# A change to a kernel

A Trainium2 kernel in raw Bass. Each change is traced through the code before it is run; then its result is given, and at the end why.

## The inputs

From the reference program:

~~~python
D_MODEL = 1024
BATCH = 1
SEQ = 256
DEPTH = 2
GRID_W = 64
Q_BLOCK = 128
HEAD_DIM = 64
ROPE_THETA = 10000.0
EPS = 1e-6
NEG_INF = -1e30
A_HEADS = 8
A_KV_HEADS = 2
B_HEADS = 8
B_BRANCHES = ((128, 1), (512, 4), (2048, 16))
NUM_BUCKETS = 32
REL_MAX_DISTANCE = 1024
C_HEADS = 16
C_Q_RANK = 256
C_KV_RANK = 128
C_NOPE_DIM = 64
C_ROPE_DIM = 32
C_V_DIM = 64
D_FF = 4 * D_MODEL
A_Q_W = A_HEADS * HEAD_DIM
A_KV_W = A_KV_HEADS * HEAD_DIM
B_W = B_HEADS * HEAD_DIM
AB_IN_W = A_Q_W + 2 * A_KV_W + 3 * B_W
AB_OUT_IN = A_Q_W + B_W
C_DOWN_W = C_Q_RANK + C_KV_RANK + C_ROPE_DIM
C_QK_DIM = C_NOPE_DIM + C_ROPE_DIM
C_OUT_IN = C_HEADS * C_V_DIM
N_EVEN = (DEPTH + 1) // 2
N_ODD = DEPTH // 2
N_MIXERS = 4
RMS_EPS = 1e-6
D_FF_2 = ((8 * D_MODEL // 3 + 255) // 256) * 256
DA_HEAD_DIM = 64
DA_HEADS = D_MODEL // (2 * DA_HEAD_DIM)
DA_QBLOCK = 128
RT_HEADS = 4
RT_KEY_DIM = D_MODEL // RT_HEADS
RT_VAL_DIM = 2 * RT_KEY_DIM
RT_CHUNK = 128
SG_WIDTH = 3 * D_MODEL
SG_GROUPS = 8
def setup_inputs(seed=0):
    out = dict(first_inputs(seed))
    for name, value in second_inputs(seed + 1).items():
        if name != "x":
            out[name + "_2"] = value
    return out
def setup_inputs(seed=0):
    import zlib
    import numpy as np
    out = dict(_drawn_inputs(seed))
    spreads = {}
    factors = {'norm_mix_g': 4.603,
     'a_q_norm_g': 8.0,
     'a_k_norm_g': 8.0,
     'c_q_norm_g': 8.0,
     'c_kv_norm_g': 4.633,
     'ffn1_norm_2': 3.913,
     'ffn2_norm_2': 5.488,
     'da_q_gain_2': 7.313,
     'da_k_gain_2': 7.709,
     'da_subln_2': 10.739,
     'rt_subln_2': 58.045}
    for name, (base, spread) in spreads.items():
        noise = np.random.default_rng([zlib.crc32(name.encode()), seed]).standard_normal(out[name].shape)
        drawn = base * np.exp(spread * noise) if base else spread * noise
        out[name] = __import__('jax').numpy.asarray(drawn.astype(out[name].dtype))
    for name, factor in factors.items():
        out[name] = (out[name] * factor).astype(out[name].dtype)
    return out
~~~

## The kernel

This version passes the check below. Parts that the changes do not touch are left out, as marked.

~~~python
from contextlib import ExitStack
import math
import numpy as np
import concourse.bass as bass
from concourse import mybir
F32 = mybir.dt.float32
F32R = mybir.dt.float32r
BF16 = mybir.dt.bfloat16
ALU = mybir.AluOpType
ACT = mybir.ActivationFunctionType
AX_X = mybir.AxisListType.X
P = 128
T = 256
TB = T // P
D = 1024
KC = D // P
SLAB = 2048
IN_W = SLAB // KC
# ... lines 19 to 21 left out
EPS = 1e-6
WARM = 12
FINAL_Q = 4
HD = 64
A_HEADS, B_HEADS, C_HEADS, DA_HEADS, RT_HEADS = 8, 8, 16, 8, 4
C_NOPE, C_ROPE, C_RANK = 64, 32, 256
C_QK = C_NOPE + C_ROPE
RT_DV = 512
D_FF = 4096
# ... lines 31 to 36 left out
MLP_G = D_FF // IN_W
SWI_G = D_FF2 // IN_W
STAGES = [
    ("ab_in", 9), ("ab_out", 4), ("mlp0", 2 * MLP_G),
    ("c_in", 5), ("c_out", 4), ("mlp1", 2 * MLP_G),
    ("swi0", 3 * SWI_G), ("da_in", 12), ("da_out", 4), ("swi1", 3 * SWI_G),
    ("swi2", 3 * SWI_G), ("rt_in", 24), ("rt_out", 8), ("swi3", 3 * SWI_G),
]
FIRST = {}
_n = 0
for _name, _count in STAGES:
# ... lines 48 to 54 stand in the diff
_n = 0
_m = 0
# ... lines 57 to 64 stand in the diff
    if _name[:3] in ("mlp", "swi"):
        FED[_name] = _n
        _n += MLP_G if _name[:3] == "mlp" else SWI_G
SUMS = {}
SIDES = {}
ACTED = {}
_n = 0
_k = 0
_m = 0
for _name, _count in STAGES:
    if _name[:3] in ("mlp", "swi"):
        SUMS[_name] = _n
        SIDES[_name] = _k
        ACTED[_name] = _m
        _n += MLP_G if _name[:3] == "mlp" else 3 * SWI_G
# ... lines 80 to 87 left out
G_AQ, G_AK, G_CQ, G_CKV, G_DQ, G_DK, G_SUB, G_RT = 0, 1, 2, 4, 5, 6, 7, 8
# ... lines 89 to 91 left out
def program(nc, weights, x, gains, columns, consts, rel_bias, lam, rope_gain, scratch, out):
    with ExitStack() as ctx:
        def sb(name, shape, dt=F32):
            return ctx.enter_context(nc.sbuf_tensor(name, shape, dt))
# ... lines 96 to 100 left out
        h = sb("h", [P, TB, D])
        xn = sb("xn", [P, TB * D])
        xhl = sb("xhl", [P, 2, KC, T], F32R)
        xh, xl = xhl[:, 0, :, :], xhl[:, 1, :, :]
        hid = sb("hid", [P, 3, 2 * T])
        hidh = sb("hidh", [P, 3, 2, T], F32R)
        hidl = sb("hidl", [P, 3, 2, T], F32R)
        big = sb("big", [P, 40 * T])
        gain = sb("gain", [P, D])
        mats = sb("mats", [P, 5 * P])
        tabs = sb("tabs", [P, 2048])
        cols = sb("cols", [P, G_ALL])
# ... lines 113 to 118 stand in the diff
        half_sum = sb("half_sum", [P, 1])
        mean_eps = sb("mean_eps", [P, 2, TB])
        scale_out = sb("scale_out", [P, 2, TB])
        eps_raw = sb("eps_raw", [P, TB])
        std = sb("std", [P, TB])
        rstd = sb("rstd", [P, TB])
# ... lines 125 to 142 left out
        gain_loaded = sem("gain_loaded")
# ... lines 144 to 149 left out
        h_ready = sem("h_ready")
        sum_ready = sem("sum_ready")
        half_ready = sem("half_ready")
        std_ready = sem("std_ready")
        rstd_ready = sem("rstd_ready")
        xn_ready = sem("xn_ready")
# ... lines 156 to 160 left out
        def S(name):
            if name not in SEMS:
                SEMS[name] = sem(name)
            return SEMS[name]
        def W(part, n, k, lo, hi, width=IN_W):
# ... lines 166 to 181 left out
        def split_high(act, m, i=None):
            act.wait_ge(raw_loaded[m % RAW], after(16 * (m // RAW + 1), i, 16))
            if m >= SPLIT:
                act.wait_ge(slab_used, after(m - SPLIT + 1, i, RAW))
            nc.scalar.copy(whi[:, m % SPLIT, :], raw[:, m % RAW, :]).then_inc(hi_ready, 1)
        def split_low(dve, m, i=None):
            dve.wait_ge(hi_ready, after(m + 1, i, RAW))
            nc.vector.tensor_tensor(wlo[:, m % SPLIT, :], raw[:, m % RAW, :],
                                    whi[:, m % SPLIT, :].bitcast(F32),
                                    ALU.subtract).then_inc(lo_ready, 1)
# ... lines 192 to 195 left out
        def project_features(n, bank, blocks=(0, 1)):
# ... lines 197 to 202 left out
        def project_wide(n, banks, blocks=(0, 1)):
# ... lines 204 to 215 left out
        def project_tokens(n, bank, lo=0, hi=IN_W, blocks=range(TB)):
            w = hi - lo
            for t in blocks:
                for k in range(KC):
                    mm = three(bank[:, t * w:(t + 1) * w],
                               xh[:, k, t * P:(t + 1) * P], xl[:, k, t * P:(t + 1) * P],
                               W(whi, n, k, lo, hi), W(wlo, n, k, lo, hi), k == 0, k == KC - 1)
            return mm
        def project_out(n, fh, fl, first=False, last=False, blocks=range(TB), halves=range(2)):
            for t in blocks:
                for k in range(OUT_K):
                    for half in halves:
                        sl = slice(half * 512, half * 512 + 512)
                        mm = three(accs[:, 2 * t + half, :],
                                   fh(k)[:, t * P:(t + 1) * P], fl(k)[:, t * P:(t + 1) * P],
                                   W(whi, n, k, sl.start, sl.stop, D),
                                   W(wlo, n, k, sl.start, sl.stop, D),
                                   first and k == 0, last and k == OUT_K - 1)
            return mm
# ... lines 235 to 262 stand in the diff
        def first_tokens(pe, n, q, bank):
            def part(t, first, low):
                for k in range(first, first + 4):
                    dst = bank[:, t * T:(t + 1) * T]
                    if low:
                        mm = nc.tensor.matmul(dst, xl[:, k, t * P:(t + 1) * P], W(whi, n, k, 0, T), start=False,
                                              stop=k == KC - 1)
                    else:
                        nc.tensor.matmul(dst, xh[:, k, t * P:(t + 1) * P], W(whi, n, k, 0, T), start=k == 0,
                                         stop=False)
                        nc.tensor.matmul(dst, xh[:, k, t * P:(t + 1) * P], W(wlo, n, k, 0, T), start=False,
# ... lines 274 to 324 left out
        def first_wide(pe, n, q):
# ... lines 326 to 342 left out
            turn_part(pe, q, 3)
# ... lines 344 to 348 left out
            part(4, True).then_inc(slab_used, 1)
            pe.wait_ge(lo_ready, n + 2)
            project_wide(n + 1, in_banks(1)).then_inc(slab_used, 1)
        def in_banks(second):
# ... lines 353 to 369 stand in the diff
                f = (b // 2) * D + (4 * (b % 2) + c) * P
                mm = nc.tensor.transpose(up[b][:, c * P:(c + 1) * P], xn[:, f:f + P], ident)
            mm.then_inc(turned, 1)
        def turn_block(pe, q, t):
            for b in (2 * t, 2 * t + 1):
                turn_part(pe, q, b)
# ... lines 376 to 391 stand in the diff
                act.wait_ge(turned, 4 * q + b + 1)
                c = 4 * (b % 2)
                nc.scalar.copy(xh[:, c:c + 4, t * P:(t + 1) * P],
                               up[b][:, :].rearrange("p (c n) -> p c n", c=4)).then_inc(xh_ready, 1)
        def bring_table(function):
            nc.scalar.activation(table_sb[:, :], eps[:, :], function)
# ... lines 398 to 425 stand in the diff
                first_high(act, 1)
                split_high(act, n + 1)
                for t in range(TB):
                    act.wait_ge(x_loaded[t], 16)
                act.sem_inc(h_ready, len(PIECES))
                for p in range(len(PIECES)):
                    square_piece(act, s, p)
                return
            else:
                square_piece(act, s, 0)
                square_piece(act, s, 1)
# ... lines 437 to 459 stand in the diff
            t, lo, hi = PIECES[p]
            if q == 0:
                dve.wait_ge(x_loaded[t], 16)
            else:
                dve.wait_ge(h_ready, tick(s, p))
            wait_gain(dve, q)
            nc.vector.tensor_tensor(xn[:, t * D + lo:t * D + hi], h[:, t, lo:hi], gain[:, lo:hi],
                                    ALU.mult).then_inc(xn_ready, 1)
        def half_bias(dve, s):
            dve.wait_ge(sum_ready, tick(s, 1))
            nc.vector.tensor_scalar(half_sum[:, :], ssq[:, 1:2], 1.0 / D, EPS, ALU.mult, ALU.add
                                    ).then_inc(half_ready, 1)
        def raw_stats(dve, s):
            half_bias(dve, s)
            dve.wait_ge(sum_ready, tick(s, 2))
            nc.vector.tensor_scalar(mean_eps[:, s % 2, 0:1], ssq[:, 0:1], 1.0 / D, EPS, ALU.mult, ALU.add
                                    ).then_inc(half_ready, 1)
# ... lines 477 to 482 stand in the diff
                nc.vector.reciprocal(rstd[:, :], std[:, :]).then_inc(rstd_ready, 1)
                dve.wait_ge(rstd_ready, ROOTS[s] + 1)
                nc.vector.tensor_scalar(scale_out[:, s % 2, :], rstd[:, :], 0.5, None, ALU.mult
                                        ).then_inc(S("scale_ready"), 1)
            else:
                dve.wait_ge(half_ready, STATS[s] + 3)
                nc.vector.reciprocal(scale_out[:, s % 2, :], mean_eps[:, s % 2, :]).then_inc(S("scale_ready"), 1)
        def take_low(dve, q, parts):
            for b in parts:
                t = b // 2
                dve.wait_ge(xh_ready, 4 * q + b + 1)
                c = 4 * (b % 2)
                nc.vector.tensor_tensor(xl[:, c:c + 4, t * P:(t + 1) * P],
                                        up[b][:, :].rearrange("p (c n) -> p c n", c=4),
# ... lines 497 to 540 stand in the diff
                first_low(dve, 0)
                take_low(dve, q, (2,))
                first_low(dve, 1)
            else:
                gain_piece(dve, q, s, 1)
                take_low(dve, q, (0, 1))
                add_piece(dve, u, 2, n, factor)
                gain_piece(dve, q, s, 2)
                take_low(dve, q, (2,))
            if q in TOKEN_Q:
                split_low(dve, n + 1)
                take_low(dve, q, (3,))
            else:
# ... lines 554 to 560 stand in the diff
                return
            version = u if u < 4 else u + 1
            t, lo, hi = PIECES[p]
            if p == 0:
                dve.wait_ge(h_ready, tick(version, 2))
            if p < 2:
                dve.wait_ge(acc_ready, 2 * u + p + 1)
            else:
                dve.wait_ge(slab_used, n)
            if u in SCALED:
                dve.wait_ge(S("scale_ready"), SCALES.index(SCALED[u]) + 1)
                factor = scale_out[:, SCALED[u] % 2, t:t + 1]
            nc.vector.scalar_tensor_tensor(
                h[:, t, lo:hi], accs[:, 2 * t + lo // 512:2 * t + hi // 512, :].rearrange("p a n -> p (a n)"),
                factor, h[:, t, lo:hi], ALU.mult, ALU.add).then_inc(h_ready, 1)
# ... lines 576 to 609 left out
        def run_feed_tensor(pe, name, kind, q, q_next):
# ... lines 611 to 625 left out
            pe.wait_ge(S("feed_hidden_low"), FED[name] + g)
            last_slabs(pe, order[-2][3], hidden(g - 1), hidden(g), q_next,
                       ready=lambda: pe.wait_ge(S("feed_hidden_low"), FED[name] + g + 1))
        def spread_rows(pe, name):
            pe.wait_ge(rstd_ready, ROOTS[FEED_NORM[name]] + 1)
# ... lines 631 to 633 left out
        def feed_tensor(pe, name, kind, s, i, per):
# ... lines 635 to 643 left out
            else:
                pe.wait_ge(S("feed_hidden_low"), after(FED[name] + g + 1, i, per))
                project_out(n, lambda k: hidh[:, g % per, k, :], lambda k: hidl[:, g % per, k, :],
                            first=g == 0 and i is None).then_inc(slab_used, 1)
        def ahead(n, name, kind, left):
            count = 2 * MLP_G if kind == "mlp" else 3 * SWI_G
            return n + 2 < SLABS and n < FIRST[name] + count - left
        def flat2(ap):
            return ap.rearrange("p (a n) -> p a n", a=2)
        def feed_scalar(act, name, kind, s, i, per):
            what, g, j, n = s
            if ahead(n, name, kind, 1):
                split_high(act, n + 2, i)
            if what == "out":
                return
# ... lines 659 to 664 stand in the diff
                nc.scalar.copy(flat2(slot), sum_parts(g == 1)[0 if begin else 1]).then_inc(S("feed_side"), 1)
            elif j == 0:
                act.wait_ge(slab_used, after(n + 1, i, RAW))
                nc.scalar.copy(flat2(slot), sum_parts(0)[0 if begin else 1]).then_inc(S("feed_side"), 1)
# ... lines 669 to 673 left out
            if j == (kind != "mlp"):
                act.wait_ge(S("feed_hidden"), after(FED[name] + g + 1, i, per))
                nc.scalar.copy(hidh[:, g % per, :, :].rearrange("p a n -> p (a n)"), slot
                               ).then_inc(S("feed_hidden_high"), 1)
        def feed_vector(dve, name, kind, s, i, per):
            what, g, j, n = s
            if ahead(n, name, kind, 2):
                split_low(dve, n + 2, i)
            if what == "out":
                return
            slot = hid[:, g % per, :]
# ... lines 685 to 690 stand in the diff
                else:
                    nc.vector.tensor_tensor(flat2(part), sum_parts(second)[0], flat2(part), ALU.add
                                            ).then_inc(S("feed_sum"), 1)
            if kind == "mlp":
# ... lines 695 to 714 left out
                nc.vector.tensor_tensor(slot, slot, side, ALU.mult).then_inc(S("feed_hidden"), 1)
            dve.wait_ge(S("feed_hidden_high"), after(FED[name] + g + 1, i, per))
            nc.vector.tensor_tensor(hidl[:, g % per, :, :].rearrange("p a n -> p (a n)"), slot,
                                    hidh[:, g % per, :, :].rearrange("p a n -> p (a n)").bitcast(F32),
# ... lines 719 to 725 stand in the diff
        va = big[:, 13 * T:14 * T].rearrange("p (t n) -> p t n", t=TB)
        vb = big[:, 14 * T:18 * T].rearrange("p (t n) -> p t n", t=TB)
        toep = big[:, 18 * T:18 * T + B_HEADS * WIN].rearrange("p (h n) -> p h n", h=B_HEADS)
        def half(u):
            return slice(64 * (u % 2), 64 * (u % 2) + 64)
        qc, kc, qr_c = area(0, 8), area(8, 8), area(16, 4)
        kr_c, kr_cos = big[:, 20 * T:21 * T], big[:, 21 * T:22 * T]
        q_cos = area(22, 2)
        vc = big[:, 32 * T:40 * T].rearrange("p (t n) -> p t n", t=TB)
        n_ab = FIRST["ab_in"]
        n_abo = FIRST["ab_out"]
# ... lines 737 to 769 left out
        def ab_tensor(pe):
# ... lines 771 to 850 left out
            pe.wait_ge(rstd_ready, ROOTS[0] + 1)
# ... lines 852 to 880 left out
            out_piece(0, blocks=(1,)).then_inc(slab_used, 1)
# ... lines 882 to 891 left out
            out_piece(1, blocks=(1,), halves=(1,)).then_inc(slab_used, 1)
# ... lines 893 to 896 left out
        def ab_scalar(act):
            def high(s):
                split_high(act, n_ab + s)
            def square(i):
# ... lines 901 to 904 left out
                nc.scalar.activation(tok_view(square_tok, kind), kind_bank(kind), ACT.Square).then_inc(S("ab_sq"), 1)
# ... lines 906 to 913 left out
            def take(i):
                act.wait_ge(S("ab_turned"), i + 1)
                dst = ka[:, 0, :] if i == 0 else qa[:, 2 * i - 2:2 * i, :].rearrange("p c n -> p (c n)")
                nc.scalar.copy(dst, accs[:, 3, 0:T if i == 0 else 2 * T]).then_inc(S("ab_taken"), 1)
            def v_copy(s, dst, lo):
                act.wait_ge(slab_used, n_ab + s + 1)
                act.wait_ge(rstd_ready, ROOTS[0] + 1)
                for t in range(TB):
                    ins = nc.scalar.activation(dst[:, t, :], ab_bank(s)[:, t * T + lo:(t + 1) * T], ACT.Copy,
                                               scale=rstd[:, t:t + 1])
                ins.then_inc(S("ab_v"), 1)
            def exps(u):
# ... lines 926 to 928 left out
                for b in range(TB):
                    dst = prob4[:, u % 4, b * T:(b + 1) * T]
                    src = dst if u >= A_HEADS else head_bank(u)[:, b * T:(b + 1) * T]
                    nc.scalar.activation(dst, src, ACT.Exp, bias=nmx[:, u % 4, b:b + 1], scale=HD ** -0.5,
                                         accum_out=den[:, u % 4, b:b + 1]).then_inc(S("att_exp"), 1)
            def turned_copy(u):
# ... lines 935 to 937 left out
                nc.scalar.copy(hid[:, u % 2, :], turn_bank[:, :]).then_inc(S("att_turned_copy"), 1)
# ... lines 939 to 975 left out
        def ab_vector(dve):
            def low(s):
                split_low(dve, n_ab + s)
            def sums(i):
# ... lines 980 to 982 left out
                nc.vector.tensor_reduce(sums8[:, i % 2, 0:TB * g],
                                        square_tok[:, 0:TB * g * HD].rearrange("p (g n) -> p g n", n=HD),
                                        AX_X, ALU.add).then_inc(S("ab_sums"), 1)
            def normed(i):
# ... lines 987 to 989 left out
                nc.vector.reciprocal(rstd8[:, i % 2, 0:TB * g], std8[:, i % 2, 0:TB * g]).then_inc(S("ab_rstd"), 1)
                dve.wait_ge(S("ab_rstd"), i + 1)
                unit = by_head(tok_view(unit_tok, kind))
                scale = rstd8[:, i % 2, 0:TB * g].rearrange("p (t h) -> p t h", t=TB).unsqueeze(3).broadcast_to(
                    [P, TB, g, HD])
                nc.vector.tensor_tensor(unit, by_head(kind_bank(kind)), scale, ALU.mult).then_inc(S("ab_normed"), 1)
            def roped(i):
# ... lines 997 to 1000 left out
                unit, cross, dst = (by_head(tok_view(tile, kind)) for tile in (unit_tok, cross_tok, roped_tok))
# ... lines 1002 to 1006 left out
                nc.vector.tensor_tensor(dst, unit, cos, ALU.mult).then_inc(S("ab_turns"), 1)
                h2 = HD // 2
                for lo in (0, h2):
                    nc.vector.tensor_tensor(cross[:, :, :, lo:lo + h2], unit[:, :, :, h2 - lo:HD - lo],
                                            sin[:, :, :, lo:lo + h2], ALU.mult).then_inc(S("ab_turns"), 1)
                dve.wait_ge(S("ab_turns"), 3 * (i + 1))
                flat, flat_cross = roped_tok[:, 0:TB * w], cross_tok[:, 0:TB * w]
                nc.vector.tensor_tensor(flat, flat, flat_cross, ALU.add).then_inc(S("ab_roped"), 1)
            def plain(i):
                s = (3, 4, 6, 7)[i]
                at = 2 * (i >= 2)
                dst = (qb, kb_)[i % 2][:, at:at + 2, :]
# ... lines 1019 to 1041 left out
            def back(u):
                dve.wait_ge(S("att_exp"), TB * (u + 1))
                nc.vector.reciprocal(rden[:, u % 4, :], den[:, u % 4, :]).then_inc(S("att_rden"), 1)
# ... lines 1045 to 1055 left out
            dve.wait_ge(half_ready, STATS[0] + 3)
# ... lines 1057 to 1090 left out
        def table_vector(dve):
            dve.wait_ge(S("rel_table"), 1)
            nc.vector.scalar_tensor_tensor(tab_sb[:, :], up[3][:, :], 8.0, cnt_sb[:, :],
                                           ALU.mult, ALU.add).then_inc(S("rel_sum"), 1)
# ... lines 1095 to 1110 left out
        def c_tensor(pe):
# ... lines 1112 to 1179 left out
            project_tokens(n_c + 1, accs[:, 1, :], blocks=(1,)).then_inc(slab_used, 1)
# ... lines 1181 to 1185 left out
            down_turn(up[1], xn[:, 2 * T:4 * T]).then_inc(S("c_turned"), 1)
# ... lines 1187 to 1264 left out
        def c_scalar(act):
            def gained(dst, src, column):
                return nc.scalar.activation(dst, src, ACT.Copy, scale=cols[:, column:column + 1])
            def root(i):
                act.wait_ge(S("c_sq"), i + 1)
                for t in range(TB):
                    ins = nc.scalar.activation(std8[:, i, t:t + 1], c_sums[:, i, t:t + 1], ACT.Sqrt,
                                               bias=eps_ab[:, t:t + 1], scale=1.0 / (C_RANK if i else P))
# ... lines 1273 to 1278 left out
            def exps(u):
# ... lines 1280 to 1282 left out
                for b in range(TB):
                    nc.scalar.activation(prob4[:, u % 4, b * T:(b + 1) * T], head_bank(u)[:, b * T:(b + 1) * T],
                                         ACT.Exp, bias=nmx[:, u % 4, b:b + 1], scale=scale_c[:, b:b + 1],
                                         accum_out=den[:, u % 4, b:b + 1]).then_inc(S("att_exp"), 1)
            def turned_copy(u):
                act.wait_ge(S("att_turned"), C_BASE + u + 1)
                act.wait_ge(S("att_o"), C_BASE + u - 1)
                nc.scalar.copy(hid[:, u % 2, :], turn_bank[:, :]).then_inc(S("att_turned_copy"), 1)
# ... lines 1291 to 1303 left out
            for t in range(TB):
                ins = nc.scalar.activation(c_junk[:, t * P:(t + 1) * P], accs[:, 1, t * T:t * T + P], ACT.Square,
                                           accum_out=c_sums[:, 0, t:t + 1])
# ... lines 1307 to 1312 left out
            for t in range(TB):
                ins = nc.scalar.activation(xn[:, (5 + 2 * t) * T:(6 + 2 * t) * T], cq_tok[:, t * T:(t + 1) * T], ACT.Square,
                                           accum_out=c_sums[:, 1, t:t + 1])
# ... lines 1316 to 1396 left out
        def c_vector(dve):
# ... lines 1398 to 1417 left out
            def back(u):
                dve.wait_ge(S("att_exp"), TB * (C_BASE + u + 1))
                nc.vector.reciprocal(rden[:, u % 4, :], den[:, u % 4, :]).then_inc(S("att_rden"), 1)
# ... lines 1421 to 1430 left out
            dve.wait_ge(half_ready, STATS[2] + 3)
# ... lines 1432 to 1441 left out
            nc.vector.reciprocal(rstd8[:, 0, 0:TB], std8[:, 0, 0:TB]).then_inc(S("c_rstd"), 1)
# ... lines 1443 to 1457 left out
            nc.vector.tensor_tensor(kr_c, kr_cos, sub_o[:, T:2 * T], ALU.add).then_inc(S("c_krope"), 1)
            query_rope(0, up[2])
            dve.wait_ge(S("c_std"), 2)
            nc.vector.reciprocal(rstd8[:, 1, 0:TB], std8[:, 1, 0:TB]).then_inc(S("c_rstd"), 1)
# ... lines 1462 to 1560 left out
        def da_tensor(pe):
# ... lines 1562 to 1669 left out
            project_out(n_do, *o_features(0), first=True, blocks=(0,)).then_inc(slab_used, 1)
# ... lines 1671 to 1678 left out
            project_out(n_do + 1, *o_features(1), blocks=(1,), halves=(1,)).then_inc(slab_used, 1)
# ... lines 1680 to 1686 left out
        def da_scalar(act):
            def high(s):
                split_high(act, n_d + s)
            def v_copy(p):
# ... lines 1691 to 1694 left out
                act.wait_ge(rstd_ready, ROOTS[6] + 1)
                for t in range(TB):
                    ins = nc.scalar.activation(vd[:, p % 2, t, :], da_bank(s)[:, t * T:(t + 1) * T], ACT.Copy,
                                               scale=rstd[:, t:t + 1])
                ins.then_inc(S("d_v"), 1)
            def square(kind, p):
# ... lines 1701 to 1704 left out
                nc.scalar.activation(sq_tok[:, i % 2, :], da_bank(s), ACT.Square).then_inc(S("d_sq"), 1)
            def root(kind, p):
                i = qk(kind, p)
                act.wait_ge(S("d_sums"), i + 1)
                act.wait_ge(S("scale_ready"), SCALES.index("eps") + 1)
# ... lines 1710 to 1713 left out
            def take(kind, p):
                act.wait_ge(S("d_qk_turned"), qk(kind, p) + 1)
                g = G_DQ if kind == "q" else G_DK
                nc.scalar.activation(qkd[kind][:, 2 * (p % 2):2 * (p % 2) + 2, :].rearrange("p c n -> p (c n)"),
                                     qk_bank[kind], ACT.Copy, scale=cols[:, g:g + 1]).then_inc(S("d_taken"), 1)
            def exps(u):
                act.wait_ge(S("d_neg_max"), u + 1)
                for m in range(2):
                    for b in range(TB):
                        piece = probd[:, u % 2, m, span(b)]
                        at = 2 * (u % 2) + m
                        nc.scalar.activation(piece, piece, ACT.Exp, bias=nmx[:, at, b:b + 1], scale=HD ** -0.5,
                                             accum_out=den[:, at, b:b + 1]).then_inc(S("d_exp"), 1)
# ... lines 1727 to 1731 left out
            def o_square(r):
                act.wait_ge(S("d_values"), 2 * r + 2)
                nc.scalar.activation(oq_tok, o_bank[:, :], ACT.Square).then_inc(S("d_o_sq"), 1)
            def o_root(r):
                act.wait_ge(S("d_o_mean"), r + 1)
                nc.scalar.activation(ostd[:, :], omean[:, :], ACT.Sqrt).then_inc(S("d_o_std"), 1)
            def o_high(r):
                act.wait_ge(S("d_o_turned"), r + 1)
                nc.scalar.activation(o_high_of(r).rearrange("p c n -> p (c n)"), o_turned_bank(r)[:, :],
                                     ACT.Copy, scale=ls[:, 4:5]).then_inc(S("d_o_high"), 1)
# ... lines 1742 to 1805 left out
        def da_vector(dve):
            def low(s):
                split_low(dve, n_d + s)
            def sums(kind, p):
                i = qk(kind, p)
                dve.wait_ge(S("d_sq"), i + 1)
                nc.vector.tensor_reduce(ssum8[:, i % 2, :], sq_tok[:, i % 2, :].rearrange("p (g n) -> p g n", n=HD),
                                        AX_X, ALU.add).then_inc(S("d_sums"), 1)
            def normed(kind, p):
                s, i = da_at(kind, p), qk(kind, p)
                dve.wait_ge(S("d_std"), i + 1)
                nc.vector.reciprocal(rstd8[:, i % 2, :], std8[:, i % 2, :]).then_inc(S("d_rstd"), 1)
# ... lines 1818 to 1839 left out
            def combined(u):
                at, r, hd = 2 * (u % 2), u // 2, u % 2
                dve.wait_ge(S("d_exp"), 4 * (u + 1))
                nc.vector.reciprocal(rden[:, u % 2, :], den[:, at + 1, :]).then_inc(S("d_rden"), 1)
# ... lines 1844 to 1849 left out
                for b in range(TB):
                    first = probd[:, u % 2, 0, span(b)]
                    nc.vector.scalar_tensor_tensor(first, probd[:, u % 2, 1, span(b)], rlam[:, u % 2, b:b + 1],
                                                   first, ALU.mult, ALU.add).then_inc(S("d_probs"), 1)
            def o_mean(r):
# ... lines 1855 to 1859 left out
                nc.vector.scalar_tensor_tensor(omean[:, :], osum[:, :], 1.0 / P,
                                               oeps[:, r % 2, :, :].rearrange("p t h -> p (t h)"),
                                               ALU.mult, ALU.add).then_inc(S("d_o_mean"), 1)
            def o_normed(r):
                dve.wait_ge(S("d_o_std"), r + 1)
                nc.vector.reciprocal(orstd[:, :], ostd[:, :]).then_inc(S("d_o_rstd"), 1)
# ... lines 1866 to 1880 left out
            dve.wait_ge(half_ready, STATS[6] + 3)
# ... lines 1882 to 1933 left out
        def lambda_sums(dve):
            dve.wait_ge(lam_loaded, 16)
            for k in range(2):
                nc.vector.tensor_tensor_reduce(sub_rstd[:, k * HD:(k + 1) * HD], lamb[:, 2 * k * HD:(2 * k + 1) * HD],
                                               lamb[:, (2 * k + 1) * HD:(2 * k + 2) * HD], 1.0, 0.0,
                                               ALU.mult, ALU.add, ls[:, k:k + 1]).then_inc(S("lam_sums"), 1)
            nc.vector.tensor_scalar(ls[:, 4:5], cols[:, G_SUB:G_SUB + 1], 1.0 - LAM_INIT, None,
                                    ALU.mult).then_inc(S("lam_step"), 1)
        def lambda_vector(dve):
# ... lines 1943 to 1945 left out
            nc.vector.tensor_scalar(ls[:, 3:4], ls[:, 5:6], -LAM_INIT, None, ALU.add).then_inc(S("lam_step"), 1)
# ... lines 1947 to 1968 left out
        def rt_tensor(pe):
# ... lines 1970 to 2032 left out
            for s in range(6):
# ... lines 2034 to 2043 left out
                project_out(n, *rt_features(s), first=s == 0, blocks=(1,)).then_inc(slab_used, 1)
# ... lines 2045 to 2047 left out
        def rt_scalar(act):
            def stats(u):
# ... lines 2050 to 2058 left out
                for t in range(TB):
                    ins = nc.scalar.activation(std8[:, 0, t:t + 1], rt_sums[:, t:t + 1], ACT.Sqrt,
                                               bias=eps_raw[:, t:t + 1], scale=1.0 / RT_DV)
                ins.then_inc(S("r_std"), 1)
            def high_pair(p):
# ... lines 2064 to 2066 left out
                for c in range(2):
                    ins = nc.scalar.activation(rt_high(2 * p + c), pair_bank(p)[:, c * T:(c + 1) * T], ACT.Copy,
                                               scale=cols[:, G_RT + 2 * p + c:G_RT + 2 * p + c + 1])
                ins.then_inc(S("r_high"), 1)
            raw_root_scalar(act, 9)
            for m in range(RT_HEADS * RT_SLABS):
# ... lines 2073 to 2081 left out
                if j in (4, 5):
                    act.wait_ge(slab_used, n_r + m + 1)
                    if m == 4:
                        act.wait_ge(rstd_ready, ROOTS[9] + 1)
                    if u >= 2:
                        act.wait_ge(S("r_gated"), u - 1)
                    for t in range(TB):
                        ins = nc.scalar.activation(gate_rt[:, u % 2, t, (j - 4) * T:(j - 3) * T],
                                                   rt_bank(m)[:, t * T:(t + 1) * T], ACT.Silu,
                                                   scale=rstd[:, t:t + 1])
# ... lines 2092 to 2100 left out
        def rt_vector(dve):
# ... lines 2102 to 2108 left out
            def gated(u):
                dve.wait_ge(S("r_std"), u + 1)
                nc.vector.reciprocal(rstd8[:, 0, 0:TB], std8[:, 0, 0:TB]).then_inc(S("r_rstd"), 1)
# ... lines 2112 to 2125 left out
            dve.wait_ge(half_ready, STATS[9] + 3)
            nc.vector.tensor_scalar(eps_raw[:, :], mean_eps[:, 1, :], EPS, None, ALU.mult
                                    ).then_inc(S("scale_ready"), 1)
            nc.vector.reciprocal(rt_square[:, :], mean_eps[:, 1, :]).then_inc(S("r_square"), 1)
# ... lines 2130 to 2158 left out
        def _(sp):
# ... lines 2160 to 2174 left out
            for p, (t, lo, hi) in enumerate(PIECES):
                sp.wait_ge(h_ready, tick(11, p))
                sp.dma_start(out[0, t * P:(t + 1) * P, lo:hi], h[:, t, lo:hi]).then_inc(out_stored, 16)
            sp.wait_ge(out_stored, 16 * len(PIECES))
        @block.gpsimd
        def _(pool):
            nc.gpsimd.memset(zero[:, :], 0.0).then_inc(filled, 1)
            nc.gpsimd.memset(eps[:, :], EPS).then_inc(filled, 1)
# ... lines 2183 to 2190 left out
            pool.wait_ge(xn_ready, 3)
# ... lines 2192 to 2200 left out
            unit, cross, dst = (by_head(tok_view(tile, "q1")) for tile in (unit_tok, cross_tok, roped_tok))
# ... lines 2202 to 2205 left out
            nc.gpsimd.tensor_tensor(dst, unit, cos, ALU.mult).then_inc(S("rope_ready"), 1)
            for lo in (0, HD // 2):
                nc.gpsimd.tensor_tensor(cross[:, :, :, lo:lo + HD // 2], unit[:, :, :, HD // 2 - lo:HD - lo],
                                        sin[:, :, :, lo:lo + HD // 2], ALU.mult).then_inc(S("rope_ready"), 1)
            pool.wait_ge(S("rope_ready"), 7)
            nc.gpsimd.tensor_tensor(roped_tok, roped_tok, cross_tok, ALU.add).then_inc(S("ab_roped"), 1)
            pool.wait_ge(S("rel_stored"), 16)
            diagonals = bass.AP(scratch.tensor, P - 1, [[B_HEADS * REL - 1, P], [REL, B_HEADS], [1, WIN]])
            pool.dma_start(toep, diagonals).then_inc(S("rel_read"), 16)
            for q in range(1, 10):
                pool.wait_ge(xn_ready, 3 * q)
                s = q if q < FINAL_Q else q + 1
# ... lines 2218 to 2226 stand in the diff
                        if u >= 2:
                            pool.wait_ge(S("d_biased"), 4 * (u - 1))
                        nc.gpsimd.tensor_scalar(slope_dist[:, u % 2, :], dist, 8.0 * 2.0 ** (-8.0 * (u + 1) / DA_HEADS),
                                                None, ALU.mult).then_inc(S("d_slope"), 1)
# ... lines 2231 to 2234 left out
        def _(act):
            act.dma_start(gain[:, :], gains[0:1, :].broadcast_to([P, D])).then_inc(S("first_gain"), 16)
# ... lines 2237 to 2239 left out
            bring_table(ACT.Sqrt)
            raw_scalar(act, 0, 0, FIRST["ab_in"])
            act.dma_start(tabs[:, 2 * T:C_DEC - C_TAB], consts[:, C_TAB + 2 * T:C_DEC]).then_inc(tabs_loaded, 16)
            act.dma_start(mats[:, P:5 * P], consts[:, P:5 * P]).then_inc(tabs_loaded, 16)
            ab_scalar(act)
            norm_scalar(act, 1, 1, FIRST["mlp0"])
            run_feed(act, "mlp0", "mlp", feed_scalar)
            norm_scalar(act, 2, 2, FIRST["c_in"])
# ... lines 2248 to 2254 stand in the diff
            norm_scalar(act, 6, 7, FIRST["swi1"])
            run_feed(act, "swi1", "swi", feed_scalar)
            norm_scalar(act, 7, 8, FIRST["swi2"])
            run_feed(act, "swi2", "swi", feed_scalar)
            norm_scalar(act, 8, 9, FIRST["rt_in"])
            rt_scalar(act)
            norm_scalar(act, 9, 10, FIRST["swi3"])
            run_feed(act, "swi3", "swi", feed_scalar)
        @block.vector
        def _(dve):
            norm_vector(dve, 0, 0, FIRST["ab_in"])
            ab_vector(dve)
            dve.wait_ge(cols_loaded, 16)
            dve.wait_ge(tabs_loaded, 32)
            norm_vector(dve, 1, 1, FIRST["mlp0"], 0)
            run_feed(dve, "mlp0", "mlp", feed_vector)
            norm_vector(dve, 2, 2, FIRST["c_in"], 1)
# ... lines 2272 to 2278 stand in the diff
            norm_vector(dve, 6, 7, FIRST["swi1"], 5)
            run_feed(dve, "swi1", "swi", feed_vector)
            norm_vector(dve, 7, 8, FIRST["swi2"], 6, 0.5)
            run_feed(dve, "swi2", "swi", feed_vector)
            norm_vector(dve, 8, 9, FIRST["rt_in"], 7, 0.5)
            rt_vector(dve)
            norm_vector(dve, 9, 10, FIRST["swi3"], 8)
            run_feed(dve, "swi3", "swi", feed_vector)
            for p in range(len(PIECES)):
                add_piece(dve, 9, p, SLABS, 0.5)
        @block.tensor
        def _(pe):
            pe.wait_ge(filled, 1)
            stay_warm(WARM)
# ... lines 2293 to 2297 left out
            run_feed_tensor(pe, "mlp1", "mlp", 3, FINAL_Q)
            run_feed_tensor(pe, "swi0", "swi", FINAL_Q, 5)
# ... lines 2300 to 2439 left out
~~~

## The check

Each version is built for the chip and then run in the instruction-level simulator with its race detector on. The run must end, and the outputs must be finite and agree with the reference within bounds. A version can fail by a data race, a semaphore race, a deadlock, NaN or inf, wrong values, a read of memory that it has not written, or a refusal by the build. The simulator fills memory that was never written with NaN and refuses most reads of bytes that still belong to an earlier tile.

## Change 1, to the kernel above

~~~diff
--- before.py
+++ after.py
@@ -48,7 +48,6 @@
     FIRST[_name] = _n
     _n += _count
 SLABS = _n
-PLAIN_NORMS = (4,)
 ROOT_NORMS = (0, 2, 5, 6, 7, 8, 9, 10)
 STATS = {}
 ROOTS = {}
@@ -57,8 +56,8 @@
 for _s in range(11):
     STATS[_s] = _n
     ROOTS[_s] = _m
-    _n += 1 if _s in PLAIN_NORMS else 3
-    _m += 2 if _s in PLAIN_NORMS else 1 if _s in ROOT_NORMS else 0
+    _n += 3
+    _m += _s in ROOT_NORMS
 FED = {}
 _n = 0
 for _name, _count in STAGES:
@@ -113,6 +112,10 @@
         zero = sb("zero", [P, 512], BF16)
         eps = sb("eps", [P, 1])
         ssq = sb("ssq", [P, 3])
+        final_ssq = sb("final_ssq", [P, 3])
+        final_eps = sb("final_eps", [P, TB])
+        final_std = sb("final_std", [P, TB])
+        final_rstd = sb("final_rstd", [P, TB])
         table_sb = sb("table_sb", [P, 1])
         std8 = sb("std8", [P, 2, 8])
         rstd8 = sb("rstd8", [P, 2, 8])
@@ -235,28 +238,17 @@
         def last_slabs(pe, n, f0, f1, q, ready=None):
             pe.wait_ge(lo_ready, n + 1)
             project_out(n, *f0, blocks=(0,))
-            early = q is None or (q in RAW_Q and q != FINAL_Q)
-            if early:
-                project_out(n, *f0, blocks=(1,), halves=(0,))
+            project_out(n, *f0, blocks=(1,), halves=(0,))
             pe.wait_ge(lo_ready, n + 2)
             if ready:
                 ready()
             project_out(n + 1, *f1, last=True, blocks=(0,)).then_inc(acc_ready, 1)
-            if not early:
-                project_out(n, *f0, blocks=(1,), halves=(0,))
             project_out(n + 1, *f1, last=True, blocks=(1,), halves=(0,)).then_inc(acc_ready, 1)
             project_out(n, *f0, blocks=(1,), halves=(1,)).then_inc(slab_used, 1)
-            if q is not None and q != FINAL_Q:
+            if q is not None:
                 turn_block(pe, q, 0)
-            if q in RAW_Q and q != FINAL_Q:
                 turn_part(pe, q, 2)
             project_out(n + 1, *f1, last=True, blocks=(1,), halves=(1,)).then_inc(slab_used, 1)
-            if q is not None and q not in RAW_Q:
-                stay_warm(WARM)
-            if q == FINAL_Q:
-                turn_block(pe, q, 0)
-                stay_warm(WARM)
-                turn_part(pe, q, 2)
         def stay_warm(count):
             for _ in range(count):
                 nc.tensor.matmul(up[3][:, :], zero[:, 0:P], zero[:, :], start=True, stop=True)
@@ -353,17 +345,13 @@
             return up[2 * second], up[2 * second + 1]
         def sum_parts(second):
             return (ups[:, 2 * second:2 * second + 2, 0:T], ups[:, 2 * second:2 * second + 2, T:2 * T])
+        h_gained = big[:, 0:TB * D].rearrange("p (t n) -> p t n", t=TB)
         PIECES = ((0, 0, D), (1, 0, D // 2), (1, D // 2, D))
         TOKEN_Q = (2, 5, 8)
-        RAW_Q = (0, 1, 2, 3, 4, 5, 6, 7, 8, 9)
         SCALED = {1: 1, 3: 3, 4: 5, 6: 7, 7: 8, 9: 10}
         SCALES = [0, "ab_eps", 1, 2, "c_eps", 3, 5, 6, "eps", 7, 8, 9, "r_eps", 10]
         def tick(r, p):
-            if r in (4, 5):
-                return 12 + ((1, 3, 4), (2, 5, 6))[r - 4][p]
             return 3 * r + p + 1
-        def tick_block(s, t):
-            return 9 + 2 * t + (s - 4) if s in (4, 5) else 2 * s + t + 1
         def turn_part(pe, q, b):
             pe.wait_ge(xn_ready, 3 * q + (1 if b < 2 else b))
             for c in range(4):
@@ -376,16 +364,15 @@
         def square_piece(act, s, p):
             t, lo, hi = PIECES[p]
             act.wait_ge(h_ready, tick(s, p))
-            junk = xn if s in PLAIN_NORMS else big[:, 32 * T:40 * T]
+            junk = big[:, 32 * T:40 * T]
             nc.scalar.activation(junk[:, t * D + lo:t * D + hi], h[:, t, lo:hi], ACT.Square,
                                  accum_out=ssq[:, p:p + 1]).then_inc(sum_ready, 1)
-        def root_block(act, s, t):
-            act.wait_ge(sum_ready, tick(s, 2 * t))
-            if t == 1:
-                act.wait_ge(half_ready, STATS[s] + 1)
-            nc.scalar.activation(std[:, t:t + 1], ssq[:, 2 * t:2 * t + 1], ACT.Sqrt,
-                                 bias=half_sum[:, :] if t else eps[:, :],
-                                 scale=1.0 / D).then_inc(std_ready, 1)
+        def square_gained(act, p):
+            t, lo, hi = PIECES[p]
+            act.wait_ge(S("final_gained"), p + 1)
+            act.wait_ge(sum_ready, tick(FINAL_Q, p))
+            nc.scalar.activation(big[:, 32 * T + t * D + lo:32 * T + t * D + hi], h_gained[:, t, lo:hi], ACT.Square,
+                                 accum_out=final_ssq[:, p:p + 1]).then_inc(sum_ready, 1)
         def take_high(act, q, parts):
             for b in parts:
                 t = b // 2
@@ -398,28 +385,9 @@
         def norm_scalar(act, q, s, n):
             if s not in (1, 3):
                 bring_table(ACT.Sqrt)
-            if q in RAW_Q:
-                raw_scalar(act, q, s, n)
-                return
-            square_piece(act, s, 0)
-            root_block(act, s, 0)
+            raw_scalar(act, q, s, n)
+        def raw_scalar(act, q, s, n):
             if q == 0:
-                split_high(act, n)
-            take_high(act, q, (0, 1))
-            square_piece(act, s, 1)
-            square_piece(act, s, 2)
-            root_block(act, s, 1)
-            take_high(act, q, (2, 3))
-            split_high(act, n + 1)
-        def raw_scalar(act, q, s, n):
-            if q == FINAL_Q:
-                square_piece(act, s - 1, 0)
-                root_block(act, s - 1, 0)
-                square_piece(act, s, 0)
-                square_piece(act, s - 1, 1)
-                square_piece(act, s - 1, 2)
-                root_block(act, s - 1, 1)
-            elif q == 0:
                 take_high(act, q, (0, 1))
                 first_high(act, 0)
                 take_high(act, q, (2, 3))
@@ -437,23 +405,23 @@
             take_high(act, q, (0, 1, 2))
             split_high(act, n + 1)
             take_high(act, q, (3,))
+            square_piece(act, s, 2)
             if q == FINAL_Q:
-                square_piece(act, s, 1)
-            square_piece(act, s, 2)
+                for p in range(len(PIECES)):
+                    square_gained(act, p)
         def raw_root_scalar(act, s):
             act.wait_ge(half_ready, STATS[s] + 3)
             nc.scalar.activation(std[:, :], mean_eps[:, s % 2, :], ACT.Sqrt).then_inc(std_ready, 1)
-        def scale_block(dve, s, t, dst, factors, done):
-            dve.wait_ge(std_ready, ROOTS[s] + t + 1)
-            nc.vector.reciprocal(rstd[:, t:t + 1], std[:, t:t + 1]).then_inc(rstd_ready, 1)
-            dve.wait_ge(rstd_ready, ROOTS[s] + t + 1)
-            for block_, lo, hi in PIECES:
-                if block_ == t:
-                    nc.vector.scalar_tensor_tensor(dst[:, lo:hi], h[:, t, lo:hi], rstd[:, t:t + 1],
-                                                   factors[:, lo:hi], ALU.mult, ALU.mult).then_inc(done, 1)
+        def final_root_scalar(act):
+            nc.scalar.activation(final_std[:, :], mean_eps[:, FINAL_Q % 2, :], ACT.Sqrt).then_inc(S("final_std"), 1)
+        def final_root(dve):
+            dve.wait_ge(S("final_std"), 1)
+            nc.vector.reciprocal(final_rstd[:, :], final_std[:, :]).then_inc(S("final_rstd"), 1)
         def wait_gain(dve, q):
             if q == 0:
                 dve.wait_ge(S("first_gain"), 16)
+            elif q == FINAL_Q:
+                dve.wait_ge(S("gains_joined"), 1)
             else:
                 dve.wait_ge(gain_loaded, 16 * q)
         def gain_piece(dve, q, s, p):
@@ -477,6 +445,20 @@
             dve.wait_ge(half_ready, STATS[s] + 2)
             nc.vector.scalar_tensor_tensor(mean_eps[:, s % 2, 1:2], ssq[:, 2:3], 1.0 / D, half_sum[:, :],
                                            ALU.mult, ALU.add).then_inc(half_ready, 1)
+        def final_stats(dve):
+            first, second = FINAL_Q % 2, (FINAL_Q + 1) % 2
+            dve.wait_ge(half_ready, STATS[FINAL_Q] + 3)
+            nc.vector.tensor_scalar(final_eps[:, :], mean_eps[:, first, :], EPS, None, ALU.mult
+                                    ).then_inc(S("final_eps"), 1)
+            dve.wait_ge(S("final_eps"), 1)
+            dve.wait_ge(sum_ready, tick(FINAL_Q + 1, 2))
+            nc.vector.scalar_tensor_tensor(half_sum[:, :], final_ssq[:, 1:2], 1.0 / D, final_eps[:, 1:2],
+                                           ALU.mult, ALU.add).then_inc(half_ready, 1)
+            nc.vector.scalar_tensor_tensor(mean_eps[:, second, 0:1], final_ssq[:, 0:1], 1.0 / D, final_eps[:, 0:1],
+                                           ALU.mult, ALU.add).then_inc(half_ready, 1)
+            dve.wait_ge(half_ready, STATS[FINAL_Q + 1] + 2)
+            nc.vector.scalar_tensor_tensor(mean_eps[:, second, 1:2], final_ssq[:, 2:3], 1.0 / D, half_sum[:, :],
+                                           ALU.mult, ALU.add).then_inc(half_ready, 1)
         def raw_root(dve, s):
             if s in ROOT_NORMS:
                 dve.wait_ge(std_ready, ROOTS[s] + 1)
@@ -497,44 +479,12 @@
                                         xh[:, c:c + 4, t * P:(t + 1) * P].bitcast(F32),
                                         ALU.subtract).then_inc(xl_ready, 1)
         def norm_vector(dve, q, s, n, u=None, factor=1.0):
-            def scales(t):
-                wait_gain(dve, q)
-                scale_block(dve, s, t, xn[:, t * D:(t + 1) * D], gain[:, :], xn_ready)
-            if q in RAW_Q:
-                raw_vector(dve, q, s, n, u, factor)
-                return
             if q > 0:
                 split_low(dve, n)
             add_piece(dve, u, 0, n, factor)
-            scales(0)
-            if q == 0:
-                split_low(dve, n)
-            add_piece(dve, u, 1, n, factor)
-            take_low(dve, q, (0, 1))
-            add_piece(dve, u, 2, n, factor)
-            half_bias(dve, s)
-            scales(1)
-            take_low(dve, q, (2, 3))
-            split_low(dve, n + 1)
-        def raw_vector(dve, q, s, n, u, factor):
-            if q > 0:
-                split_low(dve, n)
-            add_piece(dve, u, 0, n, factor)
-            if q == FINAL_Q:
-                dve.wait_ge(S("final_gain"), 16)
-                scale_block(dve, s - 1, 0, h[:, 0, :], final_gain, h_ready)
             gain_piece(dve, q, s, 0)
             add_piece(dve, u, 1, n, factor)
-            if q == FINAL_Q:
-                add_piece(dve, u, 2, n, factor)
-                half_bias(dve, s - 1)
-                take_low(dve, q, (0,))
-                scale_block(dve, s - 1, 1, h[:, 1, :], final_gain, h_ready)
-                gain_piece(dve, q, s, 1)
-                take_low(dve, q, (1,))
-                gain_piece(dve, q, s, 2)
-                take_low(dve, q, (2,))
-            elif q == 0:
+            if q == 0:
                 gain_piece(dve, q, s, 1)
                 gain_piece(dve, q, s, 2)
                 take_low(dve, q, (0, 1))
@@ -554,7 +504,9 @@
                 take_low(dve, q, (3,))
                 split_low(dve, n + 1)
             raw_stats(dve, s)
-            if s not in ROOT_NORMS:
+            if q == FINAL_Q:
+                final_stats(dve)
+            elif s not in ROOT_NORMS:
                 raw_root(dve, s)
         def add_piece(dve, u, p, n, factor):
             if u is None:
@@ -659,6 +611,8 @@
             slot = hid[:, g % per, :]
             begin = n == FIRST[name]
             if begin and kind != "mlp":
+                if name == "swi0":
+                    final_root_scalar(act)
                 raw_root_scalar(act, FEED_NORM[name])
             if kind == "mlp":
                 act.wait_ge(slab_used, after(n + 1, i, RAW))
@@ -685,6 +639,8 @@
             begin = n == FIRST[name]
             if begin and kind != "mlp":
                 raw_root(dve, FEED_NORM[name])
+                if name == "swi0":
+                    final_root(dve)
             def whole(part, second):
                 if begin:
                     dve.sem_inc(S("feed_sum"), 1)
@@ -719,7 +675,7 @@
                                     ALU.subtract).then_inc(S("feed_hidden_low"), 1)
         prob4 = xn[:, :].rearrange("p (s n) -> p s n", n=TB * T)
         assert (MLP_G - 1) % 3 == 0
-        final_gain = hid[:, 1:3, :].rearrange("p a n -> p (a n)")
+        final_gain = big[:, 24 * T:28 * T]
         def area(chunk, n):
             return big[:, chunk * T:(chunk + n) * T].rearrange("p (c n) -> p c n", n=T)
         qa, ka, qb, kb_ = area(0, 4), area(4, 1), area(5, 4), area(9, 4)
@@ -2218,9 +2174,24 @@
                 pool.dma_start(gain[:, :], gains[s:s + 1, :].broadcast_to([P, D])).then_inc(gain_loaded, 16)
                 if q == 2:
                     c_pool(pool)
-                if q == FINAL_Q - 1:
-                    pool.wait_ge(S("feed_hidden_low"), FED["mlp1"] + MLP_G - 1)
+                if q == FINAL_Q:
+                    pool.wait_ge(S("feed_hidden_low"), FED["mlp1"] + 1)
                     pool.dma_start(final_gain, gains[4:5, :].broadcast_to([P, D])).then_inc(S("final_gain"), 16)
+                    pool.wait_ge(S("final_gain"), 16)
+                    pool.wait_ge(gain_loaded, 16 * q)
+                    nc.gpsimd.tensor_tensor(gain[:, :], gain[:, :], final_gain, ALU.mult
+                                            ).then_inc(S("gains_joined"), 1)
+                    for p, (t, lo, hi) in enumerate(PIECES):
+                        pool.wait_ge(h_ready, tick(FINAL_Q, p))
+                        nc.gpsimd.tensor_tensor(h_gained[:, t, lo:hi], h[:, t, lo:hi], final_gain[:, lo:hi],
+                                                ALU.mult).then_inc(S("final_gained"), 1)
+                    pool.wait_ge(S("final_gained"), 3)
+                    pool.wait_ge(S("final_rstd"), 1)
+                    pool.wait_ge(xn_ready, 3 * q + 3)
+                    pool.wait_ge(sum_ready, tick(FINAL_Q, 2))
+                    for t, lo, hi in PIECES:
+                        nc.gpsimd.tensor_scalar(h[:, t, lo:hi], h_gained[:, t, lo:hi], final_rstd[:, t:t + 1], None,
+                                                ALU.mult).then_inc(h_ready, 1)
                 if q == 5:
                     pool.wait_ge(tabs_loaded, 32)
                     for u in range(DA_HEADS):
@@ -2248,7 +2219,7 @@
             c_scalar(act)
             norm_scalar(act, 3, 3, FIRST["mlp1"])
             run_feed(act, "mlp1", "mlp", feed_scalar)
-            norm_scalar(act, FINAL_Q, 5, FIRST["swi0"])
+            norm_scalar(act, FINAL_Q, FINAL_Q, FIRST["swi0"])
             run_feed(act, "swi0", "swi", feed_scalar)
             norm_scalar(act, 5, 6, FIRST["da_in"])
             da_scalar(act)
@@ -2272,7 +2243,7 @@
             c_vector(dve)
             norm_vector(dve, 3, 3, FIRST["mlp1"], 2)
             run_feed(dve, "mlp1", "mlp", feed_vector)
-            norm_vector(dve, FINAL_Q, 5, FIRST["swi0"], 3)
+            norm_vector(dve, FINAL_Q, FINAL_Q, FIRST["swi0"], 3)
             run_feed(dve, "swi0", "swi", feed_vector)
             norm_vector(dve, 5, 6, FIRST["da_in"], 4, 0.5)
             da_vector(dve)
~~~

### Trace

1. The diff, in order.
- `STATS` grows 3 per norm; `ROOTS` grows 1 per root norm.
- New SBUF tiles `final_ssq`, `final_eps`, `final_std`, `final_rstd`, a few columns each.
- `last_slabs` takes the early order for every `q`, including `FINAL_Q`.
- `h_gained` is `big` 0..8T. `tick` becomes `3r+p+1`.
- `square_piece` always uses `big` 32T..40T as junk; `square_gained` is new and increments `sum_ready`.
- `raw_scalar` and `norm_vector` lose the plain and final branches; `scale_block` and `root_block` go.
- `final_root_scalar`, `final_root` and `final_stats` are new; `wait_gain` gets a `gains_joined` arm.
- The first `swi0` step of `feed_scalar` and `feed_vector` calls the two final roots.
- `final_gain` moves to `big` 24T..28T.
- Pool at `q == FINAL_Q` joins the gains, writes `h_gained`, and later writes `h`.
- The calls for norm 4 pass `s = 4`.

2. Counts of `std_ready` and `rstd_ready`. `ROOT_NORMS` is (0, 2, 5, ...), so `ROOTS[0]=0`, `ROOTS[2]=1`, `ROOTS[5]=2`. Norm 4 now gives no increment to either semaphore, because its root uses `final_std` and `final_rstd`. `raw_root(dve, 5)` waits for 3, the third increment. The counts agree.

3. Counts of `half_ready`. `STATS[4]=12`, `STATS[5]=15`. `raw_stats(dve, 4)` makes 13, 14, 15. `final_stats` waits for 15, then makes 16 (`half_sum`), 17 (`mean_eps[:, 1, 0:1]`), waits `STATS[5]+2 = 17`, and makes 18. The overwrite of `half_sum` follows its last reader, which made 15. `final_eps` is read after `dve.wait_ge(S("final_eps"), 1)`.

4. Counts of `sum_ready`. `square_piece` for `s = 4` makes 13, 14, 15. `square_gained` makes 16, 17, 18, and `final_stats` waits for `tick(5, 2) = 18`. Could the junk in `big` 32T..40T be written twice unordered? `act.wait_ge(sum_ready, tick(FINAL_Q, p))` orders each second write after the first. That closes.

5. Counts of `h_ready`. The adds for `u = 3` write version 4: 13, 14, 15. Pool's last loop makes 16, 17, 18. `add_piece` for `u = 4` has version 5 and waits for `tick(5, 2) = 18`. Before overwriting `h`, Pool waits `xn_ready` 15 (the gain pieces have read `h`) and `sum_ready` 15 (the squares have read it). Its own reads of `h` into `h_gained` are covered by `final_gained` 3.

6. Gains. Pool's DMA into `gain` uses row 5 (`q + 1`) and `final_gain` row 4. Both waits, `final_gain` 16 and `gain_loaded` 64, stand before the in-place multiply, and DVE waits `gains_joined`. The next overwrite of `gain` waits `xn_ready` 15 at `q = 5`. The operands are all SBUF, so GpSimd may take them.

7. `big` while these live. Pool waits `feed_hidden_low` at `FED["mlp1"] + 1`, so the c mixer has fed its output into `h` and `mlp1` is running. The tiles at 0..24T and 32T..40T that are printed belong to that mixer. Some lines that use 24T..32T are left out. The DA mixer's later use of 0..8T follows the add pieces of `u = 4`, which need `scale_ready` from norm 5 and `h_ready` 18.

8. Arithmetic. With m = mean(h²)+EPS, the second norm of `h·g4/sqrt(m)` has denominator sqrt(mean((h g4)²)+EPS·m) after the factor cancels. `final_eps` is EPS·m and the joined gain is g4·g5, so this agrees.

9. Now the root: `final_root_scalar` is one line, an ACT Sqrt that reads `mean_eps[:, FINAL_Q % 2, :]`, slot 0, and increments `final_std`. It has no wait. Its neighbour `raw_root_scalar` has `act.wait_ge(half_ready, STATS[s] + 3)`, but that call comes after it: `if name == "swi0": final_root_scalar(act)`, then `raw_root_scalar(act, FEED_NORM[name])`. The bytes are written by DVE in `raw_stats(dve, 4)`, signalled by `half_ready` 14 and 15. Does some earlier ACT wait imply those?

10. ACT's waits before it, from norm 4 on:
- `square_piece` waits `h_ready` 13..15, from DVE adds that precede `raw_stats`.
- `take_high` waits `turned`, from PE after `xn_ready`, again before `raw_stats`.
- `split_high(n + 1)` and `split_high(n + 2)` wait `raw_loaded` and `slab_used`.
- `square_gained` waits `final_gained`, where Pool waited only `h_ready` and gain semaphores, and ACT's own `sum_ready`.

11. Could `slab_used` carry it? In DVE's order for `q = 4` the lines are `take_low(dve, q, (3,))`, `split_low(dve, n + 1)`, `raw_stats(dve, s)`. PE's slabs `n` and `n + 1` of `swi0` need `xl`, and `lo_ready` up to `n + 2`, all incremented before `raw_stats`. The `split_low` of slab `n + 2` does come after `raw_stats`, but it waits for ACT's `split_high` of that slab, and ACT asks nothing of it before the root. Some lines of `first_wide` and of the `raw` loads are left out, but the printed needs all precede `raw_stats`.

12. The read of slot 0 is thus unordered with DVE's writes of columns 0 and 1. ACT's last `square_gained` needs only Pool's products. `final_stats` in fact holds the `half_ready` 15 wait, but on DVE's queue, which gives ACT nothing. In time the DVE write would probably be earlier, since Pool's multiply is slow, so the numbers may come out right. The Trainium skill's overview states that the engines run in parallel and synchronize only through semaphores, so probable timing is no order.

13. The remaining place: `last_slabs` with `q = 4` now issues `turn_block` and `turn_part` 2 as norms 1 and 3 do. DVE's gain pieces depend on adds, which need `acc_ready` and `slab_used` increments that PE issues before the matching turns. No cycle appears. Pool waits `final_rstd`, which DVE gives at the first `swi0` step without needing Pool's `h`.

14. Weighing: counts and arithmetic hold, and no deadlock shows. The one fault is the missing wait in `final_root_scalar`: a read by ACT of `mean_eps` slot 0, with DVE's write ordered against it by nothing printed. The forecast is that the race detector reports it.

Verdict before the run: it fails with a data race (chance of passing: 9 in 100).

### Result

The version failed with a data race.

~~~text
RaceCondition: Single-core race (core 0)
READ(mean_eps) without proper synchronization with prior op WRITE(mean_eps) which is DVE instruction #495, but this READ is only synchronized with DVE instructions through #490.
Prior Instruction I-2768 : DVE TensorScalarPtr wait:S[sum_ready]>=15 out=[dt.float32@mean_eps_set:[[4, 128], [1, 1]]] in=[dt.float32@ssq_set:[[3, 128], [1, 1]], 0.0009765625, 0.000001] op0=AluOpType.mult reverse0=False op1=AluOpType.add reverse1=False apply_transpose=False is_tensor_scalar_addr=False is_scalar_tensor_tensor=False is_tensor_tensor_scan=False negate_second_output=False  update:S[half_ready]++1
Current Instruction I-933 : ACT Activation out=[dt.float32@final_std_set:[[2, 128], [1, 2]]] in=[dt.float32@mean_eps_set:[[4, 128], [1, 2]], 0, 1, 0] func=ActivationFunctionType.Sqrt  update:S[final_std]++1
~~~

## Trying a fix

Step 9 found this fault: I-933, the ACT Sqrt into `final_std`, reads `mean_eps` while synchronized with DVE only through #490, and DVE #495 is the `raw_stats` write. The repair is a wait for `half_ready` 15, covering both columns, inside `final_root_scalar`.

~~~diff
--- before.py
+++ after.py
@@ -414,4 +414,5 @@
             nc.scalar.activation(std[:, :], mean_eps[:, s % 2, :], ACT.Sqrt).then_inc(std_ready, 1)
         def final_root_scalar(act):
+            act.wait_ge(half_ready, STATS[FINAL_Q] + 3)
             nc.scalar.activation(final_std[:, :], mean_eps[:, FINAL_Q % 2, :], ACT.Sqrt).then_inc(S("final_std"), 1)
         def final_root(dve):
~~~

The wait counts 13, 14 and 15, so both columns of slot 0 are written before the Sqrt reads them. Increments 16 to 18 come from DVE after its own wait for 15, so they are ordered. DVE reaches 15 without `final_std`, so no cycle forms. The remaining risk is a second fault, likeliest in the left-out users of `big` at 24T..28T or 0..8T. Chance of passing: 80 in 100.

The patched version passed the check.

The run confirms that the one added wait gives ACT's read of `mean_eps` the order it lacked and that no second fault appears; the patched version was not run on a chip. The patch cures the fault: it waits for the column-1 write, the last that the read needs, and gives up no part of the change. The try's "likeliest" second fault in `big` was a guess at left-out lines, and the check reported none.

## Why change 1 failed

The rule comes from the Trainium skill's overview: engines run in parallel, only semaphores order them, and unsynced access to the same memory is a real hazard. A chip could read stale statistics here; the failed version was not run on one.

Before the change, the first root of this pair did not read `mean_eps`. `root_block` read `ssq`, which ACT itself had written, after a wait for `sum_ready`, and waited for `half_ready` before it used `half_sum`.

The trace in hindsight. The forecast was right, by the right cause. Step 9 decided it, with steps 10 and 11 ruling out an indirect order; the reported race settles their doubt about the left-out lines of `first_wide` and the loads. The pass of the patched version shows that nothing else in the change trips the check.

Step 7 is false where it says the printed tiles at 0..24T and 32T..40T "belong to that mixer": `va`, `vb` and `toep`, which start in the same range, belong to the ab mixer. Its view of 24T..32T rests on left-out lines.

Step 10 is false where it says that Pool "waited only `h_ready` and gain semaphores": before its products Pool also waits `xn_ready` 12 and `feed_hidden_low` at `FED["mlp1"] + 1`. Both come from DVE work that precedes `raw_stats(dve, 4)`, so the conclusion stands.

Step 12 is false in "needs only Pool's products": `square_gained` also waits `sum_ready` `tick(FINAL_Q, p)`, ACT's own increments, as step 4 quotes. The conclusion stands, because neither wait follows `raw_stats`.

To carry over. When a change adds a read of a shared statistic ahead of an existing reader on the same engine, check that the new read stands behind a wait that orders it after the last write it needs. The wait may be its own or an earlier one on the same engine, and it may reach the writer through other engines' signals. A wait in the call after the read, or on another engine's queue that sends it no later signal, orders nothing for it.
